# A change to a kernel

A Trainium2 kernel in raw Bass. Each change is traced through the code before it is run; then its result is given, and at the end why.

## The inputs

From the reference program:

~~~python
D_MODEL = 1024
BATCH = 1
SEQ = 256
DEPTH = 2
HEAD_DIM = 64
N_HEADS_A = D_MODEL // (2 * HEAD_DIM)
N_HEADS_B = D_MODEL // (2 * HEAD_DIM)
N_KV_B = N_HEADS_B // 4
N_HEADS_C = D_MODEL // HEAD_DIM
WINDOW_B = 128
DILATION_PAIRS = ((128, 1), (512, 4), (2048, 16))
BLOCK = 128
D_FF = 4 * D_MODEL
EPS = 1e-6
EVEN_IN_WIDTH = 3 * N_HEADS_A * HEAD_DIM + N_HEADS_B * HEAD_DIM + 2 * N_KV_B * HEAD_DIM
EVEN_MIX_WIDTH = (N_HEADS_A + N_HEADS_B) * HEAD_DIM
ODD_IN_WIDTH = 3 * N_HEADS_C * HEAD_DIM + N_HEADS_C
ODD_MIX_WIDTH = N_HEADS_C * HEAD_DIM
N_MIXERS = 2
N_ML_LAYERS = (DEPTH + 1) // 2
N_NSA_LAYERS = DEPTH // 2
RMS_EPS = 1e-6
LN_EPS = 1e-6
NEG_INF = -1e30
ML_INNER = 2 * D_MODEL
ML_HEADS = 4
ML_DH = ML_INNER // ML_HEADS
ML_CONV = 4
ML_QKV_BLK = 4
ML_NBLK = ML_INNER // ML_QKV_BLK
ML_CHUNK = 64
NSA_HEADS = 16
NSA_GROUPS = 4
NSA_HPG = NSA_HEADS // NSA_GROUPS
NSA_DK = 64
NSA_DV = 64
NSA_INNER = NSA_HEADS * NSA_DV
ROPE_DIM = NSA_DK // 4
CMP_BLOCK = 32
def setup_inputs(seed=0):
    out = dict(first_inputs(seed))
    for name, value in second_inputs(seed + 1).items():
        if name != "x":
            out[name + "_2"] = value
    return out
def setup_inputs(seed=0):
    import zlib
    import numpy as np
    out = dict(_drawn_inputs(seed))
    spreads = {}
    factors = {'g_mix': 3.781,
     'a_q_gain': 8.0,
     'a_k_gain': 8.0,
     'b_q_gain': 8.0,
     'b_k_gain': 8.0,
     'c_q_gain': 8.0,
     'c_k_gain': 8.0,
     'ml_norm_2': 3.593,
     'ml_conv_b_2': 3.734,
     'ml_ln_w_2': 8.0,
     'ml_skip_2': 8.0,
     'nsa_norm_2': 8.0,
     'nsa_b_gate_2': 29.739,
     'nsa_cmp_pe_2': 8.0,
     'final_norm_2': 25.84,
     'b_sinks': 38.913}
    for name, (base, spread) in spreads.items():
        noise = np.random.default_rng([zlib.crc32(name.encode()), seed]).standard_normal(out[name].shape)
        drawn = base * np.exp(spread * noise) if base else spread * noise
        out[name] = __import__('jax').numpy.asarray(drawn.astype(out[name].dtype))
    for name, factor in factors.items():
        out[name] = (out[name] * factor).astype(out[name].dtype)
    return out
~~~

## The kernel

This version passes the check below. Parts that the changes do not touch are left out, as marked.

~~~python
from contextlib import ExitStack, contextmanager
import numpy as np
import concourse.bass as bass
from concourse import mybir
F32 = mybir.dt.float32
F32R = mybir.dt.float32r
ALU = mybir.AluOpType
ACT = mybir.ActivationFunctionType
AX = mybir.AxisListType
P = 128
S = 256
TT = S // P
# ... lines 13 to 15 left out
D_FF = 4 * D
# ... lines 17 to 24 left out
N_CMP = (S - CMP_BLOCK) // CMP_STRIDE + 1
ROPE_DIM, ROPE_THETA = DH // 4, 500000.0
QK_SCALE = DH ** -0.5
CW = 256
# ... lines 29 to 31 left out
RING = 4
# ... lines 33 to 54 left out
def offsets(table):
    at, out = 0, {}
    for name, width in table:
        out[name] = (at, at + width)
        at += width
    return out, at
def build(nc, x, chunks, small_in, const_in, even_in, nsa_in, fnorm_in, out):
# ... lines 62 to 76 left out
    def sb(stack, name, shape, dt=F32):
        return stack.enter_context(nc.sbuf_tensor(name, shape, dt))
# ... lines 79 to 82 left out
    raw = [sb(ctx, f"raw{i}", [P, CHUNK]) for i in range(RING)]
    w_hi = [sb(ctx, f"w_hi{i}", [P, CHUNK], F32R) for i in range(RING)]
    w_lo = [sb(ctx, f"w_lo{i}", [P, CHUNK], F32R) for i in range(RING)]
# ... lines 86 to 89 left out
    bank = [ctx.enter_context(nc.psum_tensor(f"bank{i}", [P, 512], F32)) for i in range(8)]
    def sm(name):
        return small[:, slice(*small_at[name])]
    def cn(name):
        return const[:, slice(*const_at[name])]
    ident, upper, ones = cn("ident"), cn("upper"), cn("ones")
    causal = cn("causal")
    raw_loaded = [sem(f"raw_loaded{i}") for i in range(RING)]
# ... lines 98 to 103 left out
    def load_chunk(sp, c, slot, first_lap=False):
        if not first_lap:
            sp.wait_ge(lo_ready, c - (RING - 1))
        src = chunks[c] if isinstance(c, int) else chunks[bass.ds(c, 1)].rearrange("a p n -> p (a n)")
        sp.dma_start(raw[slot][:, :], src).then_inc(raw_loaded[slot], 16)
    def round_chunk(act, c, lap, slot, first_lap=False):
        act.wait_ge(raw_loaded[slot], lap * 16 + 16)
        if not first_lap:
            act.wait_ge(chunk_used, c - (RING - 1))
        act.activation(w_hi[slot][:, :], raw[slot][:, :], ACT.Copy).then_inc(hi_ready, 1)
    def rest_chunk(dve, c, slot):
        dve.wait_ge(hi_ready, c + 1)
        dve.tensor_tensor(w_lo[slot][:, :], raw[slot][:, :], w_hi[slot][:, :].bitcast(F32),
                          ALU.subtract).then_inc(lo_ready, 1)
    def load_for(sp, c0, c1):
        lead = AHEAD + RING
        for c in range(c0 + lead, min(c1 + lead, N_CHUNKS)):
            load_chunk(sp, c, c % RING)
    def round_for(act, c):
        c += AHEAD
        if c < N_CHUNKS:
            round_chunk(act, c, c // RING, c % RING, c < RING)
    def rest_for(dve, c):
        c += AHEAD
        if c < N_CHUNKS:
            rest_chunk(dve, c, c % RING)
# ... lines 130 to 133 left out
    def channel_tile(pe, slot, half, dst, h_hi, h_lo, ready=None):
        for k in range(KT):
            if ready is not None:
                pe.wait_ge(ready, k + 1)
            cols = slice(k * CW + half * P, k * CW + half * P + P)
# ... lines 139 to 141 left out
    def token_tile(pe, slot, t, dst, y_hi, y_lo, k0=0, start=True, stop=True, ready=None):
        rows = slice(t * P, t * P + P)
        for k in range(KT):
            if ready is not None:
                pe.wait_ge(ready, k + 1)
            w = slice(k * CW, (k + 1) * CW)
# ... lines 148 to 151 left out
    def wide_token_tile(pe, slot, t, dst, y_hi, y_lo, k0, start, stop):
        rows = slice(t * P, t * P + P)
        for k in range(WIDE_KT):
            w = slice(k * WIDE, (k + 1) * WIDE)
# ... lines 156 to 159 left out
    def paired_channel_tile(pe, slot, half, dst, h):
        for k in range(KT):
            cols = slice(k * CW + half * P, k * CW + half * P + P)
# ... lines 163 to 172 left out
    class Norm:
# ... lines 174 to 180 left out
        def act(self, act):
# ... lines 182 to 184 left out
            for k in range(KT):
                if k % 2 == 0:
                    act.wait_ge(self.turned, k // 2 + 1)
                act.activation(self.h_hi[:, k, :], bank[4 + k // 2][:, (k % 2) * S:(k % 2) * S + S],
                               ACT.Copy, scale=self.gain[:, k:k + 1]).then_inc(self.hi_ready, 1)
        def dve(self, dve):
# ... lines 191 to 195 left out
            for t in range(TT):
                dve.tensor_scalar(self.diag[:, t, :], ident, ss[:, 2, t:t + 1], None, ALU.mult)\
                   .then_inc(self.diag_ready, 1)
            for k in range(KT):
                if k % 2 == 0:
                    dve.wait_ge(self.hi_ready, k + 2)
                dve.scalar_tensor_tensor(self.h_lo[:, k, :], bank[4 + k // 2][:, (k % 2) * S:(k % 2) * S + S],
                                         self.gain[:, k:k + 1], self.h_hi[:, k, :].bitcast(F32),
                                         ALU.mult, ALU.subtract).then_inc(self.h_lo_ready, 1)
        def pe(self, pe):
            pe.wait_ge(self.diag_ready, TT)
            for k in range(KT):
                for t in range(TT):
                    at = (k % 2) * S + t * P
                    last = pe.matmul(bank[4 + k // 2][:, at:at + P], xres[:, t, k * P:(k + 1) * P],
                                     self.diag[:, t, :], start=True, stop=True)
                if k % 2 == 1:
                    last.then_inc(self.turned, 1)
        def pe_all(self, pe):
            self.pe(pe)
            pe.wait_ge(self.h_lo_ready, KT)
    with stage() as tmp:
        squares = sb(tmp, "first_squares", [P, KT, CW])
        flag = sb(tmp, "first_flag", [P, 1])
        block = tmp.enter_context(nc.Block())
        @block.sync
        def _(sp):
            sp.dma_start(xres[:, :, :], x[0].rearrange("(t p) d -> p t d", p=P)).then_inc(x_loaded, 16)
            sp.dma_start(const[:, :], const_in).then_inc(inputs_loaded, 16)
            load_chunk(sp, 0, 0, True)
            sp.dma_start(small[:, :], small_in).then_inc(inputs_loaded, 16)
            for c in range(1, RING):
                load_chunk(sp, c, c, True)
            sp.wait_ge(inputs_loaded, 32)
        @block.scalar
        def _(act):
            act.wait_ge(x_loaded, 16)
            for g in range(D // CW):
                square_sums(act, squares, g)
            round_chunk(act, 0, 0, 0, True)
            act.wait_ge(inputs_loaded, 32)
            load_sqrt(act, flag)
        @block.vector
        def _(dve):
            rest_chunk(dve, 0, 0)
    def load_first(sp):
        for c in range(RING, RING + AHEAD):
            load_chunk(sp, c, c % RING)
    def round_first(act):
        for c in range(1, AHEAD):
            round_chunk(act, c, 0, c, True)
    def rest_first(dve):
        for c in range(1, AHEAD):
            rest_chunk(dve, c, c)
    def out_stage(name, c0, y_hi, y_lo):
        n_chunks = D // CW
        with stage() as tmp:
            squares = sb(tmp, f"{name}_squares", [P, KT, CW])
            flag = sb(tmp, f"{name}_flag", [P, 1])
            added = sem(f"{name}_added")
            block = tmp.enter_context(nc.Block())
            @block.sync
            def _(sp):
                load_for(sp, c0, c0 + n_chunks)
            @block.scalar
            def _(act):
                load_sqrt(act, flag)
                for n in range(n_chunks):
                    round_for(act, c0 + n)
                    act.wait_ge(added, n + 1)
                    square_sums(act, squares, n)
            @block.tensor
            def _(pe):
                for n in range(n_chunks):
                    c = c0 + n
                    pe.wait_ge(lo_ready, c + 1)
                    for t in range(TT):
                        last = token_tile(pe, c % RING, t, bank[c % RING][:, t * CW:(t + 1) * CW], y_hi, y_lo)
                    last.then_inc(chunk_used, 1)
            @block.vector
            def _(dve):
                for n in range(n_chunks):
                    c = c0 + n
                    rest_for(dve, c)
                    dve.wait_ge(chunk_used, c + 1)
                    res = xres[:, :, n * CW:(n + 1) * CW]
                    dve.tensor_tensor(res, bank[c % RING][:, :].rearrange("p (t n) -> p t n", t=TT), res,
                                      ALU.add).then_inc(added, 1)
    def mlp_stage(name, gain, c0, h):
        n_up = D_FF // CW
        n_down = (D // CW) * (D_FF // D)
        n_deep = D_FF // (WIDE_KT * P)
        h_hi, h_lo = h[:, :, 0, :], h[:, :, 1, :]
# ... lines 289 to 297 stand in the diff
            t0_done, added = sem(f"{name}_t0"), sem(f"{name}_added")
# ... lines 299 to 304 stand in the diff
                    load_for(sp, c0, c0 + n_up)
                @block.tensor
                def _(pe):
                    norm.pe_all(pe)
                    for n in range(n_up):
                        c = c0 + n
                        pe.wait_ge(lo_ready, c + 1)
                        if n >= RING:
                            pe.wait_ge(z_ready, 2 * (n - RING + 1))
                        for half in range(2):
                            last = paired_channel_tile(pe, c % RING, half, bank[2 * (n % RING) + half][:, :], h)
                        last.then_inc(chunk_used, 1)
                @block.scalar
                def _(act):
                    norm.act(act)
                    for n in range(n_up):
                        c = c0 + n
                        round_for(act, c)
                        act.wait_ge(chunk_used, c + 1)
                        if n >= 1:
                            act.wait_ge(z_ready, 2 * n)
# ... lines 326 to 350 stand in the diff
                def _(sp):
                    load_for(sp, d0, d0 + n_down)
                @block.scalar
                def _(act):
                    for n in range(n_down):
                        round_for(act, d0 + n)
                        g, kb = divmod(n, n_deep)
                        if kb == n_deep - 1:
                            for t in range(TT):
                                act.wait_ge(added, TT * g + t + 1)
                                act.activation(work[:, t * WIDE:(t + 1) * WIDE],
                                               xres[:, t, g * WIDE:(g + 1) * WIDE], ACT.Square,
                                               accum_out=ssq[:, t, g:g + 1])
                @block.tensor
                def _(pe):
                    for n in range(n_down):
                        c = d0 + n
                        g, kb = divmod(n, n_deep)
                        pe.wait_ge(lo_ready, c + 1)
                        for t in range(TT):
                            last = wide_token_tile(pe, c % RING, t, bank[4 + 2 * g + t][:, :], u_hi, u_lo,
                                                   kb * WIDE_KT, kb == 0, kb == n_deep - 1)
                            if kb == n_deep - 1 and t == 0:
                                last.then_inc(t0_done, 1)
                        last.then_inc(chunk_used, 1)
                @block.vector
                def _(dve):
                    for n in range(n_down):
                        g, kb = divmod(n, n_deep)
                        rest_for(dve, d0 + n)
                        if kb == n_deep - 1:
                            for t in range(TT):
                                if t == 0:
                                    dve.wait_ge(t0_done, g + 1)
                                else:
                                    dve.wait_ge(chunk_used, d0 + n + 1)
                                res = xres[:, t, g * WIDE:(g + 1) * WIDE]
                                dve.tensor_tensor(res, bank[4 + 2 * g + t][:, :], res, ALU.add).then_inc(added, 1)
                            if g == 0:
                                dve.memset(ssq[:, :, 2:4], 0.0)
    def narrow_product(pe, split, w_hi_, w_lo_, n, h_hi, h_lo):
        pe.wait_ge(split, 2)
        for k in range(KT):
            w = slice(k * n, (k + 1) * n)
            last = product(pe, bank[7][0:n, 0:S], w_hi_[:, w], w_lo_[:, w], h_hi[:, k, :], h_lo[:, k, :],
                           k == 0, k == KT - 1)
        return last
    def narrow_turn(pe, rows, n):
        for t in range(TT):
            last = pe.transpose(bank[6][:, t * n:(t + 1) * n], rows[0:n, t * P:(t + 1) * P], ident[0:n, 0:n])
        return last
    BEFORE = -2
    def proj_stage(name, gain, c0, plan, h_hi, h_lo, extra=(), ahead_pool=None, ahead_sync=None,
                   bank_read=None):
        def more(engine, name, n):
            if name == "dve" and n > 0 and plan[n][0] == "silu" and plan[n - 1][0] != "silu":
                engine.wait_ge(bank_read, reads[n])
            for who, at, work in extra:
                if (who, at) == (name, n):
                    work(engine)
        with stage() as tmp:
            norm = Norm(tmp, f"{name}n", gain, h_hi, h_lo)
            normed = [n for n, p in enumerate(plan) if p[0] == "norm"]
            n_buf = 2 if normed else 0
            sq = [sb(tmp, f"{name}_sq{i}", [P, TT, CW]) for i in range(n_buf)]
            xs = [sb(tmp, f"{name}_xs{i}", [P, TT, CW]) for i in range(n_buf)]
            ss = [sb(tmp, f"{name}_ss{i}", [P, 3, TT, CW // DH]) for i in range(n_buf)]
            sq_done, ss_ready = sem(f"{name}_sq"), sem(f"{name}_ss")
            std_ready, rstd_ready = sem(f"{name}_std"), sem(f"{name}_rstd")
            xs_ready, x_turned, x_kept = sem(f"{name}_xs"), sem(f"{name}_xturned"), sem(f"{name}_xkept")
            silu_done = sem(f"{name}_silu")
            if bank_read is None:
                bank_read = sem(f"{name}_read")
            n_chunks = len(plan)
            reads = [sum(p[0] in ("tokens", "copy") for p in plan[:n + 1]) for n in range(n_chunks)]
            silus = [sum(p[0] == "silu" for p in plan[:n + 1]) for n in range(n_chunks)]
            assert normed == list(range(len(normed)))
            block = tmp.enter_context(nc.Block())
            @block.sync
            def _(sp):
# ... lines 431 to 434 left out
            def _(pe):
# ... lines 436 to 445 left out
                for n, p in enumerate(plan):
                    c = c0 + n
                    slot = c % RING
                    pe.wait_ge(lo_ready, c + 1)
                    if n >= RING:
                        if plan[n - RING][0] == "silu":
                            pe.wait_ge(silu_done, silus[n - RING])
                        elif plan[n - RING][0] == "norm":
                            pe.wait_ge(xs_ready, n - RING + 1)
                        else:
                            pe.wait_ge(bank_read, reads[n - RING])
                    for half in range(2):
                        dst = bank[slot][:, half * S:(half + 1) * S]
                        ready = norm.h_lo_ready if n == 0 and half == 0 else None
                        tile = token_tile if p[0] in ("tokens", "norm") else channel_tile
                        last = tile(pe, slot, half, dst, h_hi, h_lo, ready=ready)
# ... lines 462 to 472 left out
            def _(act):
                def keep(n):
# ... lines 475 to 477 left out
                    for rows, dst in outs:
                        last = act.activation(dst, src[rows], ACT.Copy, scale=gain[rows])
# ... lines 480 to 483 left out
                for n in range(n_chunks + 1):
                    if n < n_chunks:
                        round_for(act, c0 + n)
                    if n in normed:
# ... lines 488 to 491 left out
                        act.activation(sq[n % 2][:, :, 0:w], bank[(c0 + n) % RING][:, :]
# ... lines 493 to 496 left out
                    if n < n_chunks and plan[n][0] == "silu":
                        act.wait_ge(chunk_used, c0 + n + 1)
                        act.activation(plan[n][1], bank[(c0 + n) % RING][:, :], ACT.Silu)\
# ... lines 500 to 507 left out
            def _(dve):
# ... lines 509 to 511 left out
                for n, p in enumerate(plan):
                    rest_for(dve, c0 + n)
                    b = bank[(c0 + n) % RING][:, :]
                    by_token = b.rearrange("p (t c) -> p t c", t=TT)
                    if p[0] == "norm":
# ... lines 517 to 532 left out
                        for t in range(TT):
                            last = dve.tensor_tensor(
                                xs[n % 2][:, t, 0:w].rearrange("p (h d) -> p h d", d=DH),
                                by_token[:, t, 0:w].rearrange("p (h d) -> p h d", d=DH),
                                ss[n % 2][:, 2, t, 0:heads].unsqueeze(2).to_broadcast([P, heads, DH]), ALU.mult)
# ... lines 538 to 541 left out
                    elif p[0] == "copy":
                        dve.wait_ge(chunk_used, c0 + n + 1)
                        dve.tensor_scalar(p[1], b, p[2], None, ALU.mult).then_inc(bank_read, 1)
                    more(dve, "dve", n)
    ALL = slice(0, P)
    HALVES = (slice(0, DH), slice(DH, P))
# ... lines 548 to 553 left out
    def attention_stage(name, jobs, y_hi, y_lo, silu_z=None, scratch=None):
        n_jobs = len(jobs)
        KEYS = (P, S)
        SC = (0, P + 1)
        PS = (0, P)
        with stage() as tmp:
            if scratch is None:
                scratch = [sb(tmp, f"{name}_work{i}", [P, 3 * P + 2]) for i in range(8)]
# ... lines 562 to 580 left out
            def _(pe):
# ... lines 582 to 602 left out
                def values(i):
                    b = jobs[i]
                    pair, half = b["head"] // 2, b["head"] % 2
                    if b["first"] and half == 0 and pair >= RING:
                        pe.wait_ge(y_lo_done, pair - RING + 1)
                    dst = bank[pair % RING]
                    rows = slice(half * DH, (half + 1) * DH)
# ... lines 610 to 626 left out
            def _(pool):
                for i, b in enumerate(jobs):
                    if b["sink"] is not None:
                        if i >= 2:
                            pool.wait_ge(exped, 2 * (i - 1))
                        for t in range(TT):
                            at = SC[t] + KEYS[t]
                            pool.tensor_copy(sc[i % 2][:, at:at + 1], b["sink"]).then_inc(sink_set, 1)
            @block.scalar
            def _(act):
# ... lines 637 to 648 left out
                def keep(i):
# ... lines 650 to 652 left out
                    act.activation(pt[i % 2][:, 0:3 * P], bank[6 + i % 2][:, 0:3 * P], ACT.Copy)\
                       .then_inc(pt_ready, 1)
                def close(i):
                    m = closing.index(i)
                    pair = jobs[i]["head"] // 2
                    if silu_z is None:
                        act.wait_ge(summed, i + 1)
                        src = bank[pair % RING][:, 0:S]
# ... lines 661 to 663 left out
                    act.activation(y_hi[:, pair, :], src, ACT.Copy).then_inc(y_hi_done, 1)
# ... lines 665 to 672 left out
            def _(dve):
# ... lines 674 to 684 left out
                def scale(i):
# ... lines 686 to 693 left out
                    for t in range(TT):
                        gate_t = None if gate_of is None else gate_of[:, t:t + 1]
                        dve.tensor_scalar(pn[i % 2][:, PS[t]:PS[t] + KEYS[t]],
                                          pr[i % 2][:, SC[t]:SC[t] + KEYS[t]], s[:, 4 + t:5 + t], gate_t,
                                          ALU.mult, *(() if gate_of is None else (ALU.mult,)))\
                           .then_inc(scaled, 1)
                def mix(i):
# ... lines 701 to 704 left out
                    dve.tensor_tensor(yf[m % 2][:, :], bank[pair % RING][:, 0:S], silu_z[:, pair, :],
                                      ALU.mult).then_inc(y_full, 1)
                def close(i):
                    m, pair = closing.index(i), jobs[i]["head"] // 2
                    src = bank[pair % RING][:, 0:S] if silu_z is None else yf[m % 2][:, :]
                    dve.wait_ge(y_hi_done, m + 1)
                    dve.tensor_tensor(y_lo[:, pair, :], src, y_hi[:, pair, :].bitcast(F32),
                                      ALU.subtract).then_inc(y_lo_done, 1)
# ... lines 713 to 737 left out
    def ec(name):
        return econst[:, slice(*even_at[name])]
    with ExitStack() as hs:
# ... lines 741 to 746 left out
        def query_gains(dve):
            dve.tensor_scalar(neg_sinks[:, :], sm("sinks"), -1.0, None, ALU.mult)
            dve.tensor_scalar(qg[:, 0:1], sm("a_q_gain"), QK_SCALE, None, ALU.mult)
            dve.tensor_scalar(qg[:, 1:2], sm("b_q_gain"), QK_SCALE, None, ALU.mult).then_inc(qg_ready, 1)
# ... lines 751 to 760 left out
        def biases(heads):
            def work(dve):
                dve.wait_ge(econst_loaded, 16)
                for h in heads:
                    slope, table = (slopes[8 + h], "ln_count") if h < 8 else (slopes[h - 8], "window")
                    dve.scalar_tensor_tensor(bias[:, h, :], ec("dist"), -float(np.float32(slope)), ec(table),
                                             ALU.mult, ALU.add)
            return work
        dup_done, bk_ready = sem("dup_done"), sem("bk_ready")
        dup_flag = sb(hs, "dup_flag", [P, 1])
        def bk_written(act):
            act.activation(dup_flag[:, :], ident[:, 0:1], ACT.Copy).then_inc(bk_ready, 1)
# ... lines 773 to 778 left out
        def dup_act(act):
            act.wait_ge(dup_done, 1)
            both = bank[6][:, :].rearrange("p (g s) -> p g s", g=2)
            for rows, dst in one_by_one(kdup, 0, 2):
                act.activation(dst, both[rows], ACT.Copy)
# ... lines 784 to 810 left out
    class Forget:
# ... lines 812 to 831 left out
        def nlog_dve(self, dve):
            dve.wait_ge(self.step, 3)
            dve.scalar_tensor_tensor(self.nlog[:, :, :], self.f[:, :, :], 0.0, self.e[:, :, :],
                                     ALU.min, ALU.subtract).then_inc(self.step, 1)
            dve.wait_ge(self.step, 4)
            dve.tensor_scalar(self.nlog[:, :, :], self.nlog[:, :, :], -1.0, None, ALU.mult)\
               .then_inc(self.nlog_ready, 1)
        def sums_dve(self, dve, more=None):
            dve.wait_ge(self.sums, 1)
            sums = bank[7][:, 0:TT * self.n].rearrange("p (t n) -> p t n", t=TT)
            dve.tensor_scalar(self.c[:, :, :], sums, -1.0, None, ALU.mult).then_inc(self.kept, 1)
# ... lines 843 to 858 left out
    with ExitStack() as hs:
# ... lines 860 to 864 left out
        def odd_gains(dve):
            dve.tensor_scalar(oqg[:, :], sm("c_q_gain"), QK_SCALE, None, ALU.mult).then_inc(oqg_ready, 1)
        def wf_dve(dve):
            dve.tensor_copy(wf_hi[:, :], sm("w_forget")).then_inc(wf_split, 1)
            dve.wait_ge(wf_split, 1)
            dve.tensor_tensor(wf_lo[:, :], sm("w_forget"), wf_hi[:, :].bitcast(F32), ALU.subtract)\
# ... lines 871 to 917 left out
    def build_blocks(pool, j):
        for m, name in enumerate(("blk_q", "blk_k", "blk_v")):
            w4 = sm(name)[:, 4 * j:4 * j + 4]
            pool.tensor_tensor(bd[j % 2][m][:, :].rearrange("p (n i) -> p n i", i=4),
                               w4.unsqueeze(1).to_broadcast([P, 32, 4]),
                               cn("blk_mask").unsqueeze(2).to_broadcast([P, 32, 4]),
                               ALU.mult).then_inc(bd_ready, 1)
# ... lines 925 to 929 left out
    with ExitStack() as hs:
# ... lines 931 to 938 left out
        def conv_dve(j):
            def work(dve):
                if j >= 4:
                    dve.wait_ge(conv_kept, j - 2)
                for tap in range(4):
                    for a in (j, j + 1):
                        w = cw[:, 4 * a + 3 - tap:4 * a + 4 - tap]
                        if tap == 0:
                            dve.tensor_scalar(acc[a % 4][:, :], X[:, a, :], w, None, ALU.mult).then_inc(tap_done, 1)
                        else:
                            dve.wait_ge(tap_done, 4 * j + 2 * tap + (a - j) - 1)
                            dve.scalar_tensor_tensor(acc[a % 4][:, tap:S], X[:, a, 0:S - tap], w,
                                                     acc[a % 4][:, tap:S], ALU.mult, ALU.add)\
                               .then_inc(tap_done, 1)
            return work
        def conv_act(j):
            def work(act):
# ... lines 956 to 959 left out
            return work
# ... lines 961 to 967 left out
    QUERY_KEYS, QUERY_AT = (P, S), (0, P)
    qk_stack = ExitStack()
    QK = sb(qk_stack, "ml_qk", [P, ML_TILES, 2, S])
    with stage() as tmp:
# ... lines 972 to 984 left out
        def _(pe):
# ... lines 986 to 1013 left out
            def scores(h):
                for t in range(TT):
                    at = slice(QUERY_AT[t], QUERY_AT[t] + QUERY_KEYS[t])
                    for a in range(ML_HEAD_TILES):
                        j = h * ML_HEAD_TILES + a
                        pe.matmul(bank[SCORE_BANK[h]][:, at], QK[:, j, 0, t * P:(t + 1) * P],
# ... lines 1020 to 1030 left out
        def _(act):
            for j in range(ML_TILES):
                act.wait_ge(heads_done, j + 1)
                act.activation(QK[:, j, :, :].rearrange("p m s -> p (m s)"), bank[4 + j % 2][:, :], ACT.Copy)\
                   .then_inc(qk_kept, 1)
            act.wait_ge(gates_added, ML_TILES)
            act.activation(g8[:, :], bank[0][0:8, 0:S], ACT.Copy).then_inc(g8_kept, 1)
# ... lines 1038 to 1060 left out
    with stage() as tmp:
# ... lines 1062 to 1072 left out
        KEYS, AT = QUERY_KEYS, QUERY_AT
# ... lines 1074 to 1079 left out
        def head_tiles(h):
            return slice(h * ML_HEAD_TILES, (h + 1) * ML_HEAD_TILES)
# ... lines 1082 to 1084 left out
        def _(pe):
            for h in range(ML_HEADS):
                for t, kt in ((0, 0), (1, 0), (1, 1)):
                    at = AT[t] + kt * P
                    last = pe.matmul(bank[DECAY_BANK[h]][:, at:at + P],
# ... lines 1090 to 1097 left out
            def values(h):
                tiles = slice(h * ML_HEAD_TILES, (h + 1) * ML_HEAD_TILES)
# ... lines 1100 to 1110 left out
        def _(dve):
            def decays(h):
                dve.wait_ge(decay_done, h + 1)
                for t in range(TT):
                    r = slice(AT[t], AT[t] + KEYS[t])
# ... lines 1116 to 1121 left out
                for t in range(TT):
                    dve.wait_ge(d_max, 2 * h + t + 1)
                    dve.tensor_scalar(stc(h, t, C_NEGM), stc(h, t, C_MAX), ml_forget.c[:, t, h:h + 1], -1.0,
                                      ALU.max, ALU.mult).then_inc(m_ready, 1)
            def weigh(h):
                for t in range(TT):
                    r = slice(AT[t], AT[t] + KEYS[t])
                    dve.wait_ge(w_ready, 2 * h + t + 1)
                    dve.scalar_tensor_tensor(dm[h][:, r], bank[SCORE_BANK[h]][:, r],
                                             (ML_INNER // ML_HEADS) ** -0.5, dm[h][:, r], ALU.mult, ALU.mult,
# ... lines 1132 to 1143 left out
            dve.tensor_tensor(all_of(C_MAX), all_of(C_R), all_of(C_R), ALU.mult).then_inc(den_ready, 1)
# ... lines 1145 to 1155 left out
            dve.tensor_tensor(all_of(C_DEN), all_of(C_MAX), mv[:, :, :, 1], ALU.mult).then_inc(var_ready, 1)
# ... lines 1157 to 1159 left out
            dve.tensor_tensor(all_of(C_EM), all_of(C_ABS), all_of(C_R), ALU.mult).then_inc(rstd, 1)
            dve.wait_ge(rstd, 2)
            dve.scalar_tensor_tensor(all_of(C_NEGM), mv[:, :, :, 0], -1.0, all_of(C_EM), ALU.mult, ALU.mult)\
               .then_inc(rstd, 1)
            for h in range(ML_HEADS):
                dve.tensor_scalar(X[:, head_tiles(h), 0:P], values_of(h, 0).rearrange("p (a c) -> p a c", c=P),
                                  mv[:, h, 0, 0:1], stc(h, 0, C_EM), ALU.subtract, ALU.mult)
        @block.scalar
        def _(act):
            def weights(h):
                for t in range(TT):
                    r = slice(AT[t], AT[t] + KEYS[t])
# ... lines 1172 to 1174 left out
            def keep(h):
                act.wait_ge(s_turned, h + 1)
                act.activation(pt[h], bank[DECAY_BANK[h]][:, 0:3 * P], ACT.Copy).then_inc(pt_kept, 1)
# ... lines 1178 to 1193 left out
    with stage() as tmp:
# ... lines 1195 to 1209 left out
        def _(pe):
# ... lines 1211 to 1218 left out
            for g in range(n_groups):
                if g >= 2:
                    pe.wait_ge(added, 2 * (g - 1))
                for kb in range(depth):
                    c = c0 + g * depth + kb
                    pe.wait_ge(lo_ready, c + 1)
                    for t in range(TT):
                        for k in range(KT):
# ... lines 1227 to 1229 left out
                            w = slice(k * CW, (k + 1) * CW)
                            rows = slice(t * P, (t + 1) * P)
                            last = product(pe, bank[4 + 2 * (g % 2) + t][:, 0:CW], y_hi[:, j, rows],
                                           y_lo[:, j, rows], w_hi[c % RING][:, w], w_lo[c % RING][:, w],
# ... lines 1234 to 1238 left out
        def _(pool):
            for j in range(ML_TILES):
                pool.wait_ge(o_mixed, j + 1)
                pool.tensor_tensor(Z[:, j, :], C[:, j, :], Z[:, j, :], ALU.mult).then_inc(o_ready, 1)
        @block.scalar
        def _(act):
            def high(j):
                act.wait_ge(o_ready, j + 1)
                act.activation(y_hi[:, j, :], Z[:, j, :], ACT.Copy).then_inc(o_hi, 1)
            load_sqrt(act, flag)
            for j in range(ML_TILES):
                act.activation(C[:, j, :], C[:, j, :], ACT.Copy, scale=skip[:, j:j + 1]).then_inc(sx_ready, 1)
# ... lines 1251 to 1264 left out
        def _(dve):
            for j in range(ML_TILES + 2):
                if j < ML_TILES:
                    dve.wait_ge(o_turned, j + 1)
                    dve.wait_ge(sx_ready, j + 1)
                    dve.scalar_tensor_tensor(C[:, j, :], bank[j % 4][:, 0:S], lnw[:, j:j + 1], C[:, j, :],
                                             ALU.mult, ALU.add).then_inc(o_mixed, 1)
                if j >= 2:
                    a = j - 2
                    dve.wait_ge(o_hi, a + 1)
                    dve.tensor_tensor(y_lo[:, a, :], Z[:, a, :], y_hi[:, a, :].bitcast(F32),
                                      ALU.subtract).then_inc(y_lo_ready, 1)
# ... lines 1277 to 1301 left out
    def nsc(name):
        return nconst[:, slice(*nsa_at[name])]
    with ExitStack() as hs:
# ... lines 1305 to 1310 left out
        def wg_dve(dve):
            dve.tensor_copy(wg_hi[:, :], sm("w_gate")).then_inc(wg_split, 1)
            dve.wait_ge(wg_split, 1)
            dve.tensor_tensor(wg_lo[:, :], sm("w_gate"), wg_hi[:, :].bitcast(F32), ALU.subtract)\
# ... lines 1315 to 1351 left out
        def pair_bank(i, half):
            return bank[4 + i % 2][:, half * S:(half + 1) * S]
        def dup_groups(i):
            def work(pe):
# ... lines 1356 to 1358 left out
                for half in range(2):
                    m, g = divmod(2 * i + half, GROUPS)
                    last = pe.matmul(pair_bank(i, half), cn("dup_odd" if g % 2 else "dup_even"),
                                     kraw[:, 4 + 2 * m + g // 2, :], start=True, stop=True)
                last.then_inc(k_dup, 1)
            return work
        def keep_high(i):
            def work(act):
                act.wait_ge(k_dup, i + 1)
                for half in range(2):
                    m, g = divmod(2 * i + half, GROUPS)
                    src = pair_bank(i, half)
                    act.activation(kc[m][0][0:DH, g, :], src[0:DH, :], ACT.Copy)
                    act.activation(kc[m][0][DH:P, g, 0:last_col], src[DH:P, 1:S], ACT.Copy).then_inc(k_hi_done, 1)
            return work
        def keep_low(i):
            def work(dve):
                dve.wait_ge(k_hi_done, 2 * (i + 1))
                for half in range(2):
                    m, g = divmod(2 * i + half, GROUPS)
                    src = pair_bank(i, half)
                    dve.tensor_tensor(kc[m][1][0:DH, g, :], src[0:DH, :], kc[m][0][0:DH, g, :].bitcast(F32),
                                      ALU.subtract)
                    dve.tensor_tensor(kc[m][1][DH:P, g, 0:last_col], src[DH:P, 1:S],
                                      kc[m][0][DH:P, g, 0:last_col].bitcast(F32),
                                      ALU.subtract).then_inc(k_lo_done, 1)
            return work
        extra = [(who, at + i, work(i)) for i in range(4)
                 for who, at, work in (("pe", 8, dup_groups), ("act", 9, keep_high), ("dve", 9, keep_low))]
# ... lines 1388 to 1401 left out
    with stage() as tmp:
# ... lines 1403 to 1432 left out
        def _(pe):
# ... lines 1434 to 1444 left out
            for m in range(2):
                c = c0 + m
                slot = c % RING
                pe.wait_ge(lo_ready, c + 1)
                for jj in range(CMP_BLOCK // 2):
                    w = slice(jj * P, (jj + 1) * P)
                    tok = slice(2 * jj, 2 * jj + (N_WIN - 1) * CMP_STRIDE + 1, CMP_STRIDE)
# ... lines 1452 to 1471 left out
            for j in range(HEADS // 2):
                for t in range(TT):
                    at = (j * TT + t) * 2 * N_CMP
                    last = pe.matmul(bank[4][:, at:at + 2 * N_CMP], qn[:, j, t * P:(t + 1) * P],
# ... lines 1476 to 1489 left out
        def _(act):
            for m in range(2):
                act.activation(pe_hl[m][0][:, :], sm("pe_v" if m else "pe_k"),
                               ACT.Copy).then_inc(pe_done, 1)
# ... lines 1494 to 1499 left out
            act.activation(hid_t[0][:, :], bank[0][:, P:P + N_WIN], ACT.Copy).then_inc(hid_t_ready, 1)
            act.wait_ge(hid_turned, 2)
            act.activation(hid_t[1][:, :], bank[1][:, P:P + N_WIN], ACT.Copy).then_inc(hid_t_ready, 1)
            act.wait_ge(cmp_done, 1)
            act.wait_ge(kcmp_cleared, 1)
            for parity, rows in enumerate(HALVES):
                last = act.activation(kcmp[rows, :, parity, :],
                                      bank[2][rows, 0:GROUPS * WIN].rearrange("p (g c) -> p g c", g=GROUPS)
                                      [:, :, 0:N_CMP], ACT.Copy)
# ... lines 1509 to 1511 left out
            act.activation(vcmp[0:N_CMP, :], bank[3][0:N_CMP, 0:GROUPS * DH], ACT.Copy)
            act.wait_ge(cstep, 3)
            act.activation(cs_flat, cs_flat, ACT.Exp).then_inc(cexp, 1)
            for n in range(8):
                act.wait_ge(c_turned, n + 1)
                act.activation(pc_t[0:N_CMP, 2 * n:2 * n + 2, :].rearrange("p h s -> p (h s)"),
                               bank[5 + n % 3][0:N_CMP, :], ACT.Copy).then_inc(c_kept, 1)
        @block.vector
        def _(dve):
            def rotate(first, end):
                for n in range(first, end):
                    if n < n_items:
# ... lines 1524 to 1526 left out
                        dve.tensor_tensor(rt[n % 2][:, 0:2, :].rearrange("p a s -> p (a s)"), bank[5 + n % 3][:, :],
                                          nsc("cos_sin"), ALU.mult).then_inc(r_mul, 1)
# ... lines 1529 to 1534 left out
            for m in range(2):
                dve.wait_ge(pe_done, 2)
                dve.tensor_tensor(pe_hl[m][1][:, :], sm("pe_v" if m else "pe_k"),
                                  pe_hl[m][0][:, :].bitcast(F32),
                                  ALU.subtract).then_inc(pe_done, 1)
# ... lines 1540 to 1558 left out
            dve.tensor_tensor(by_row, by_row, cm[:, 0, :].unsqueeze(2).to_broadcast([P, n_rows, N_CMP]),
                              ALU.subtract).then_inc(cstep, 1)
# ... lines 1561 to 1566 left out
            for t in range(TT):
                last = dve.tensor_tensor(mx[1][:, :, t, :], mx[2][:, :, t, :], g0[:, :, t, :], ALU.mult)
            last.then_inc(cexp, 1)
            dve.wait_ge(cexp, 2)
            for t in range(TT):
                last = dve.tensor_scalar(mx[2][:, :, t, :], mx[1][:, :, t, :], nsc("cmp_any")[:, t:t + 1], None,
                                         ALU.mult)
            last.then_inc(cexp, 1)
            dve.wait_ge(cexp, 3)
            dve.tensor_tensor(by_row, by_row, cm[:, 2, :].unsqueeze(2).to_broadcast([P, n_rows, N_CMP]),
                              ALU.mult).then_inc(cstep, 1)
            rotate(10, n_items + 1)
    jobs = []
    for h in range(HEADS):
        g = h // 4
        cols = slice(g * DH, (g + 1) * DH)
# ... lines 1583 to 1595 left out
    with stage() as tmp:
# ... lines 1597 to 1613 left out
        def _(dve):
# ... lines 1615 to 1619 left out
            for t in range(TT):
                dve.scalar_tensor_tensor(xn[:, t, :], xres[:, t, :], ss[:, 4 + t:5 + t], fg[:, :], ALU.mult,
                                         ALU.mult).then_inc(f_out, 1)
    ctx.close()
def shape_constants():
# ... lines 1625 to 1635 left out
    half = ROPE_DIM // 2
    for base in (0, DH):
        for d in range(half):
            rot[base + half + d, base + d] = -1.0
            rot[base + d, base + half + d] = 1.0
# ... lines 1641 to 1643 left out
    for base in (0, half, DH, DH + half):
        cos[base:base + half] = np.cos(angle).T
        sin[base:base + half] = np.sin(angle).T
# ... lines 1647 to 1741 left out
~~~

## The check

Each version is built for the chip and then run in the instruction-level simulator with its race detector on. The run must end, and the outputs must be finite and agree with the reference within bounds. A version can fail by a data race, a semaphore race, a deadlock, NaN or inf, wrong values, a read of memory that it has not written, or a refusal by the build. The simulator fills memory that was never written with NaN and refuses most reads of bytes that still belong to an earlier tile.

## Change 1, to the kernel above

~~~diff
--- before.py
+++ after.py
@@ -289,9 +289,9 @@
         with stage() as tmp:
             u_hi = sb(tmp, f"{name}_u_hi", [P, D_FF // P, S], F32R)
             u_lo = sb(tmp, f"{name}_u_lo", [P, D_FF // P, S], F32R)
-            work = sb(tmp, f"{name}_work", [P, 4 * 512])
+            work = sb(tmp, f"{name}_work", [P, 5 * 512])
             low = [work[:, i * S:(i + 1) * S] for i in range(2)]
-            z = work[:, 512:1024]
+            z = [work[:, i * 512:(i + 1) * 512] for i in (1, 4)]
             u = [work[:, (2 + i) * 512:(3 + i) * 512] for i in range(2)]
             low_ready, z_ready, u_ready = sem(f"{name}_low"), sem(f"{name}_z"), sem(f"{name}_u")
             u_hi_ready, u_lo_ready = sem(f"{name}_uhi"), sem(f"{name}_ulo")
@@ -299,6 +299,14 @@
             norm = Norm(tmp, f"{name}n", gain, h_hi, h_lo)
             hi_flat = u_hi[:, :, :].rearrange("p f s -> p (f s)")
             lo_flat = u_lo[:, :, :].rearrange("p f s -> p (f s)")
+            def keep_high(act, n):
+                act.wait_ge(u_ready, n + 1)
+                act.activation(hi_flat[:, n * 512:(n + 1) * 512], u[n % 2], ACT.Copy).then_inc(u_hi_ready, 1)
+            def keep_low(dve, n):
+                at = slice(n * 512, (n + 1) * 512)
+                dve.wait_ge(u_hi_ready, n + 1)
+                dve.tensor_tensor(lo_flat[:, at], u[n % 2], hi_flat[:, at].bitcast(F32), ALU.subtract)\
+                   .then_inc(u_lo_ready, 1)
             with nc.Block() as block:
                 @block.sync
                 def _(sp):
@@ -326,25 +334,24 @@
                         for half in range(2):
                             act.activation(low[half], bank[2 * (n % RING) + half][:, S:2 * S], ACT.Copy)\
                                .then_inc(low_ready, 1)
-                        act.wait_ge(u_ready, n + 1)
-                        act.activation(hi_flat[:, n * 512:(n + 1) * 512], u[n % 2], ACT.Copy)\
-                           .then_inc(u_hi_ready, 1)
+                        if n >= 1:
+                            keep_high(act, n - 1)
+                    keep_high(act, n_up - 1)
                 @block.vector
                 def _(dve):
                     norm.dve(dve)
                     for n in range(n_up):
-                        at = slice(n * 512, (n + 1) * 512)
                         rest_for(dve, c0 + n)
                         for half in range(2):
                             dve.wait_ge(low_ready, 2 * n + half + 1)
-                            dve.tensor_tensor(z[:, half * S:(half + 1) * S], bank[2 * (n % RING) + half][:, 0:S],
+                            dve.tensor_tensor(z[n % 2][:, half * S:(half + 1) * S], bank[2 * (n % RING) + half][:, 0:S],
                                               low[half], ALU.add).then_inc(z_ready, 1)
                         dve.wait_ge(z_ready, 2 * n + 2)
-                        dve.scalar_tensor_tensor(u[n % 2], z[:, :], 0.0, z[:, :], ALU.max, ALU.mult)\
+                        dve.scalar_tensor_tensor(u[n % 2], z[n % 2], 0.0, z[n % 2], ALU.max, ALU.mult)\
                            .then_inc(u_ready, 1)
-                        dve.wait_ge(u_hi_ready, n + 1)
-                        dve.tensor_tensor(lo_flat[:, at], u[n % 2], hi_flat[:, at].bitcast(F32), ALU.subtract)\
-                           .then_inc(u_lo_ready, 1)
+                        if n >= 1:
+                            keep_low(dve, n - 1)
+                    keep_low(dve, n_up - 1)
             d0 = c0 + n_up
             with nc.Block() as block:
                 @block.sync
~~~

### Trace

1. The hunks in diff order.
 - `work` grows from `4 * 512` to `5 * 512` floats.
 - `z` becomes two views, block 1 (cols 512:1024) and block 4 (2048:2560). `low` (0:512) and `u` (1024:2048) keep their columns.
 - New helpers: `keep_high` waits on `u_ready`, reads `u[n % 2]`, writes `hi_flat` and increments `u_hi_ready`. `keep_low` waits on `u_hi_ready`, reads `u` and `hi_flat`, writes `lo_flat` and increments `u_lo_ready`.
 - Scalar queue: the copy for trip n moves to trip n+1, after its `low` copies, with a tail call for `n_up - 1`.
 - Vector queue: `z[n % 2]` is used, the low part moves one trip later, and there is a tail call.

2. Views. The last block ends at 5*512 = 2560, the new width. Blocks 0, 1, 2, 3 and 4 hold low, z[0], u[0], u[1] and z[1], with no overlap. `z[n % 2]` is already an access pattern, so slicing it by half and passing it whole are both legal: [P, 256] and [P, 512] fp32 in SBUF. The operands start at partition 0. No new name lacks a definition.

3. Could the scalar and vector queues wait on each other for ever? n_up = 4096/256 = 16.
 - Trip 0: scalar issues both `low` copies, low_ready = 2, and no `keep_high`. Vector adds both halves (z_ready 2), then writes u[0] (u_ready 1), and does no `keep_low`.
 - Trip 1: scalar waits `z_ready` >= 2, met by vector trip 0. It issues `low` (low_ready 4), then `keep_high(0)` waits u_ready >= 1, met. Vector waits low_ready 3 and 4, writes z[1], waits z_ready 4, writes u[1], then `keep_low(0)` waits u_hi_ready >= 1, supplied by scalar trip 1.
 - Trip 7: scalar needs z_ready 14 from vector trip 6. `keep_low(6)` needs u_hi_ready 7 from scalar trip 7, whose inputs are z_ready 14 and u_ready 7.
 - Trip 15, then tails: `keep_high(15)` waits u_ready 16, and `keep_low(15)` waits u_hi_ready 16. Both counts are reached exactly.
 The chunk chain also matters: `rest_for` in vector trip n waits for `hi_ready` from scalar `round_for` in trip n, which stands before that trip's `keep_high`. No edge goes backwards.

4. Is `low` overwritten while vector reads it? Scalar trip n issues `act.wait_ge(z_ready, 2 * n)` before writing, and 2n means both adds of trips 0 to n-1 completed. The increments sit on the adds. That line is unchanged and closes the question.

5. Is `z[n % 2]` overwritten before the multiply of trip n-2 has read it? For n = 2, the write of z[0] follows `keep_low(0)` in vector trip 1. That one waited u_hi_ready >= 1, which came from `keep_high(0)` after u_ready >= 1, and that increment sits on the multiply reading z[0]. So completion is proven by semaphore. With n = 9, `keep_low(7)` in trip 8 gives u_hi_ready 8, hence multiply 7 complete. With one z buffer the moved wait would have left the rewrite at n+1 uncovered; the second buffer matches the delay.

6. Read after write on the vector engine. The Trainium skill's VectorE page warns that the DRAIN does not make a same-engine read safe.
 - z to multiply: `dve.wait_ge(z_ready, 2 * n + 2)` remains, and the count cannot be reached without both halves of trip n.
 - u to `keep_low(n - 1)`: covered through u_ready n and u_hi_ready n. `hi_flat` is covered by the same wait, since its increment rides on the scalar write.
 - The multiply of trip n directly precedes `keep_low(n - 1)`; it writes the other u buffer, as n and n-1 differ in parity.

7. Is `u[n % 2]` overwritten too early? The readers of u[0] from trip 0 are `keep_high(0)` and `keep_low(0)`. Vector trip 2 writes u[0]. Vector trip 1 waited u_hi_ready 1, so the scalar read is complete. `keep_low(0)` is on the vector queue itself, in trip 1. Between it and the new write stand the rest subtraction, the two z adds of trip 2 and the wait z_ready >= 6. The skill's PSUM page states strict FIFO for the VectorE queue, and the adds of trip 2 come later on it and have completed before the multiply starts. The earlier read is therefore behind it. Scalar `keep_high(1)` reads u[1] meanwhile, a different block.

8. PSUM. In trip n, scalar reads banks 2*(n%4) and +1; vector reads a bank only after that half's low_ready. The delayed copies touch SBUF only. PE refills at n >= 4 after z_ready 2*(n-3), so n = 4 needs 2: both adds of trip 0 done, and those adds followed the scalar reads. Nothing in this changes.

9. Semaphore counts. Each of low_ready, z_ready, u_ready, u_hi_ready and u_lo_ready has one incrementing engine, so each threshold names one definite set of increments. None is cleared in the printed lines.

10. Second block. Scalar squares write `work[:, t * WIDE:(t + 1) * WIDE]`; a pair of t values spans blocks 0 and 1 if WIDE is 512, which are low and z[0]. Those, and the PE reads of u_hi and u_lo, come after the first `nc.Block()` ends. Both tail calls stand inside that block, so `hi_flat` and `lo_flat` cols 7680:8192 are written before it closes.

11. Space. Growth is 512*4 = 2 KiB per partition. Known parts: u_hi and u_lo 64 KiB, 12 ring buffers about 96 if CHUNK is 2048, h 16, xres 8, work 10, diag 1, about 195 KiB. `small` and `const` widths are left out, so the total cannot be formed; the skill gives about 208 KiB usable. A refusal is possible but nothing printed shows it.

12. Forecast. The riskiest new access is the rewrite of z[n % 2] after the copy was delayed, closed by `keep_low`'s `dve.wait_ge(u_hi_ready, n + 1)` one trip earlier. The arithmetic is unchanged, so values should be the same. The remaining doubt is the unprinted SBUF total. The version is expected to pass.

Verdict before the run: it passes the check (chance of passing: 87 in 100).

### Result

The version passed the check. It also gave the right result on a Trainium2 chip.

## Why change 1 passed

A near version failed with a data race:

~~~text
RaceCondition: Single-core race (core 0)
WRITE(mlp0_work) without proper synchronization with prior op READ(mlp0_work) which is DVE instruction #218, but this WRITE is only synchronized with DVE instructions through #217.
Prior Instruction I-2522 : DVE TensorScalarPtr wait:S[mlp0_z]>=2 out=[dt.float32@mlp0_work_set+1024:[[2048, 128], [1, 512]]] in=[dt.float32@mlp0_work_set+512:[[2048, 128], [1, 512]], 0, dt.float32@mlp0_work_set+512:[[2048, 128], [1, 512]]] op0=AluOpType.max reverse0=False op1=AluOpType.mult reverse1=False apply_transpose=False is_tensor_scalar_addr=False is_scalar_tensor_tensor=True is_tensor_tensor_scan=False negate_second_output=False  update:S[mlp0_u]++1
[cut]
~~~

From that version to this one:

~~~diff
--- before.py
+++ after.py
@@ -290,7 +290,7 @@
             u_hi = sb(tmp, f"{name}_u_hi", [P, D_FF // P, S], F32R)
             u_lo = sb(tmp, f"{name}_u_lo", [P, D_FF // P, S], F32R)
-            work = sb(tmp, f"{name}_work", [P, 4 * 512])
+            work = sb(tmp, f"{name}_work", [P, 5 * 512])
             low = [work[:, i * S:(i + 1) * S] for i in range(2)]
-            z = work[:, 512:1024]
+            z = [work[:, i * 512:(i + 1) * 512] for i in (1, 4)]
             u = [work[:, (2 + i) * 512:(3 + i) * 512] for i in range(2)]
             low_ready, z_ready, u_ready = sem(f"{name}_low"), sem(f"{name}_z"), sem(f"{name}_u")
@@ -345,8 +345,8 @@
                         for half in range(2):
                             dve.wait_ge(low_ready, 2 * n + half + 1)
-                            dve.tensor_tensor(z[:, half * S:(half + 1) * S], bank[2 * (n % RING) + half][:, 0:S],
+                            dve.tensor_tensor(z[n % 2][:, half * S:(half + 1) * S], bank[2 * (n % RING) + half][:, 0:S],
                                               low[half], ALU.add).then_inc(z_ready, 1)
                         dve.wait_ge(z_ready, 2 * n + 2)
-                        dve.scalar_tensor_tensor(u[n % 2], z[:, :], 0.0, z[:, :], ALU.max, ALU.mult)\
+                        dve.scalar_tensor_tensor(u[n % 2], z[n % 2], 0.0, z[n % 2], ALU.max, ALU.mult)\
                            .then_inc(u_ready, 1)
                         if n >= 1:
~~~

The place most easily broken is the rewrite of `z`. Before the change, `dve.wait_ge(u_hi_ready, n + 1)` stood in the same vector trip. `u_hi_ready` follows `u_ready`, which the multiply increments, so the wait also proved that the multiply had finished reading `z`. The change delays that wait by one trip.

The near version kept one `z`. Its message names the trip 0 multiply (DVE #218, `wait:S[mlp0_z]>=2`), which reads `mlp0_work` at +512, and an unsynchronised write to the same tensor. The write is likely the first `z` add of trip 1. Before that add only #217 was proven complete, likely the second add of trip 0. By the message, the detector wants a proven completion between this read and write even where both are on the vector engine.

Here trip 1 writes `z[1]` at column 2048. `z[0]` is rewritten in trip 2, after `keep_low(0)` in trip 1 has waited `u_hi_ready` >= 1. In general, before trip n writes `z[n % 2]`, `keep_low(n - 2)` has waited `u_hi_ready` >= n - 1, which covers the multiply of trip n - 2.

The trace in hindsight. The forecast was right. Step 5 decided it: it found the wait that covers the rewrite and said that one buffer would leave the rewrite at n+1 uncovered, which is the near version's race. Step 7 goes from FIFO queue order to completed reads of `u`. The skill page it cites gives queue order; the message's "through #217" shows that the detector counts vector instructions as a prefix, and the accepted run agrees. Step 11 assumed `CHUNK` is 2048 and lacked the `small` and `const` widths; the accepted build settles the space doubt. Step 10 assumed `WIDE` is 512, but its argument rests on the end of the first block.

To carry over. When a semaphore wait moves to a later loop trip, list every buffer whose reuse it covered indirectly, including those read and rewritten on the same vector queue, and check that each rewrite still follows a wait proving the last read complete.
